# A change to a kernel

A Trainium2 kernel in Tile. Each change is traced through the code before it is run; then its result is given, and at the end why.

## The inputs

From the reference program:

~~~python
D_MODEL = 2048
BATCH = 1
SEQ = 512
DEPTH = 1
DEC_BATCH = 1
DEC_SEQ = 64
PAST_LEN = 1024
CHUNK = 64
GDN_HEADS = 16
GDN_DK = 128
GDN_DV = 128
GDN_WIDTH = GDN_HEADS * GDN_DV
CONV_W = 4
CONV_CH = 2 * GDN_HEADS * GDN_DK + GDN_WIDTH
ATT_HEADS = 16
KV_HEADS = 2
HEAD_DIM = 128
ATT_WIDTH = ATT_HEADS * HEAD_DIM
IDX_HEADS = 16
IDX_DIM = 64
TOPK_MAX = 256
Q_BLOCK = 128
REL_BUCKETS = 32
REL_MAX_DIST = 128
EPS = 1e-6
IN_SIZES = (CONV_CH, GDN_WIDTH, GDN_HEADS, GDN_HEADS,
            ATT_WIDTH, KV_HEADS * HEAD_DIM, KV_HEADS * HEAD_DIM, ATT_WIDTH,
            IDX_HEADS * IDX_DIM, IDX_DIM, IDX_HEADS,
            D_MODEL, D_MODEL)
IN_DIM = sum(IN_SIZES)
kernel_name = 'hybrid_gdn_dsa_stream_step'
_drawn_inputs = setup_inputs
def setup_inputs(seed: int = 0) -> dict:
    key = jax.random.key(seed)
    ks = jax.random.split(key, 24)
    f32 = jnp.float32
    def nrm(k, shape, s):
        return jax.random.normal(k, shape, f32) * s
    dt = jnp.exp(jax.random.uniform(ks[15], (DEPTH, GDN_HEADS), f32, math.log(1e-3), math.log(1e-1)))
    return {
        'x_prompt': nrm(ks[0], (BATCH, SEQ, D_MODEL), 1.0),
        'x_sample': nrm(ks[1], (DEC_BATCH, DEC_SEQ, D_MODEL), 1.0),
        'c_prompt': nrm(ks[2], (BATCH, D_MODEL), 1.0),
        'c_sample': nrm(ks[3], (DEC_BATCH, D_MODEL), 1.0),
        'cache_k': nrm(ks[4], (DEPTH, DEC_BATCH, PAST_LEN, KV_HEADS, HEAD_DIM), 1.0),
        'cache_v': nrm(ks[5], (DEPTH, DEC_BATCH, PAST_LEN, KV_HEADS, HEAD_DIM), 1.0),
        'cache_idx_k': nrm(ks[6], (DEPTH, DEC_BATCH, PAST_LEN, IDX_DIM), 1.0),
        'state_gdn': nrm(ks[7], (DEPTH, DEC_BATCH, GDN_HEADS, GDN_DK, GDN_DV), 0.1),
        'state_conv': nrm(ks[8], (DEPTH, DEC_BATCH, CONV_W - 1, CONV_CH), 1.0),
        'norm_w': 1.0 + nrm(ks[9], (DEPTH, D_MODEL), 0.02),
        'w_ada': nrm(ks[10], (DEPTH, D_MODEL, 3 * D_MODEL), 0.5 * D_MODEL ** -0.5),
        'b_ada': nrm(ks[11], (DEPTH, 3 * D_MODEL), 0.02),
        'w_in': nrm(ks[12], (DEPTH, D_MODEL, IN_DIM), D_MODEL ** -0.5),
        'w_conv': nrm(ks[13], (DEPTH, CONV_W, CONV_CH), CONV_W ** -0.5),
        'a_log': jnp.log(jax.random.uniform(ks[14], (DEPTH, GDN_HEADS), f32, 1.0, 16.0)),
        'dt_bias': dt + jnp.log(-jnp.expm1(-dt)),
        'gdn_norm_w': 1.0 + nrm(ks[16], (DEPTH, GDN_DV), 0.02),
        'w_branch_a': nrm(ks[17], (DEPTH, GDN_WIDTH, D_MODEL), GDN_WIDTH ** -0.5),
        'w_branch_b': nrm(ks[18], (DEPTH, ATT_WIDTH, D_MODEL), ATT_WIDTH ** -0.5),
        'w_out': nrm(ks[19], (DEPTH, D_MODEL, D_MODEL), D_MODEL ** -0.5),
        'rel_bias': nrm(ks[20], (REL_BUCKETS, ATT_HEADS), 0.5),
        'final_norm_w': 1.0 + nrm(ks[21], (D_MODEL,), 0.02),
    }
def setup_inputs(seed=0):
    import zlib
    import numpy as np
    out = dict(_drawn_inputs(seed))
    spreads = {}
    factors = {'cache_k': 6.431,
     'cache_v': 5.317,
     'cache_idx_k': 6.13,
     'gdn_norm_w': 8.0,
     'rel_bias': 7.501,
     'final_norm_w': 2.764}
    for name, (base, spread) in spreads.items():
        noise = np.random.default_rng([zlib.crc32(name.encode()), seed]).standard_normal(out[name].shape)
        drawn = base * np.exp(spread * noise) if base else spread * noise
        out[name] = __import__('jax').numpy.asarray(drawn.astype(out[name].dtype))
    for name, factor in factors.items():
        out[name] = (out[name] * factor).astype(out[name].dtype)
    return out
~~~

## The kernel

This version passes the check below. Parts that the changes do not touch are left out, as marked.

~~~python
import math
from contextlib import ExitStack
import concourse.bass as bass
import concourse.tile as tile
from concourse import mybir
F32 = mybir.dt.float32
F32R = mybir.dt.float32r
I32 = mybir.dt.int32
AF = mybir.ActivationFunctionType
ALU = mybir.AluOpType
AX = mybir.AxisListType
PSUM = bass.MemoryType.PSUM
DRAM = bass.MemoryType.DRAM
D = 2048
KO = 16
TP = 512
TS = 64
T = 576
TX = 579
# ... lines 20 to 42 left out
class Plan:
# ... lines 44 to 46 left out
        self.ready, self.by = {}, {}
# ... lines 48 to 50 left out
        self.held, self.users, self.last, self.banks = {}, {}, {}, {}
# ... lines 52 to 95 left out
    def spawn(self, gen):
        t = Task(gen)
        t.due = self.pe
        self.tasks.append(t)
# ... lines 100 to 142 left out
        self.held[key] = self.held.get(key, 0) + 1
# ... lines 144 to 149 left out
    def use(self, key, task):
        self.users.setdefault(key, []).append(task)
        return task
    def wait(self, *ts):
        while not all(t.done for t in ts):
            yield 200
class Kern(Plan):
# ... lines 157 to 193 left out
    def two(self, g, hi, lo):
        self.A.activation(hi, g, AF.Copy)
        self.V.tensor_tensor(lo, g, hi.bitcast(F32), op=ALU.subtract)
    def add(self, name, srcs, act, epi, pre=None):
        self.stream.append(dict(name=name, srcs=srcs, act=act, epi=epi, pre=pre))
    def win(self, name, c, epi, pre=None, n=128):
        self.add(name, [(self.i["w_in"][0], c, n)], lambda: self.h, epi, pre)
    def load(self, n):
        if n >= len(self.stream):
            return
        d = self.stream[n]
        m = d["m"] = sum(w for _, _, w in d["srcs"])
        raw = d["raw"] = self.wp.tile([128, 2048], F32, tag="wraw", name=f"wraw{n}")
        r3 = raw[:, :KO * m].rearrange("p (k m) -> p k m", m=m)
        at = 0
        for src, c, w in d["srcs"]:
            self.S.dma_start(r3[:, :, at:at + w], src[:, c:c + w].rearrange("(k p) m -> p k m", p=128))
            at += w
    def split(self, n, q, of=4):
# ... lines 213 to 215 left out
        if q == 0:
            d["hi"] = self.wp.tile([128, 2048], F32R, tag="whi", name=f"whi{n}")
            d["lo"] = self.wp.tile([128, 2048], F32R, tag="wlo", name=f"wlo{n}")
        w = KO * d["m"] // of
        s = slice(w * q, w * q + w)
        self.A.activation(d["hi"][:, s], d["raw"][:, s], AF.Copy)
        self.G.tensor_tensor(d["lo"][:, s], d["raw"][:, s], d["hi"][:, s].bitcast(F32), op=ALU.subtract)
    def half(self, n, s, ps, ks, hook=None):
        d = self.stream[n]
        m = d["m"]
        hi = d["hi"][:, :KO * m].rearrange("p (k m) -> p k m", m=m)
        lo = d["lo"][:, :KO * m].rearrange("p (k m) -> p k m", m=m)
# ... lines 228 to 230 left out
        for k in ks:
            for w, x in ((hi, ah), (hi, al), (lo, ah)):
# ... lines 233 to 237 left out
    def run_tile(self, n):
# ... lines 239 to 244 left out
        def hook1(i):
            if i == 10:
                self.load(n + 3)
# ... lines 248 to 251 left out
    def consts(self, ctx):
# ... lines 253 to 261 left out
        self.px = ctx.enter_context(tc.tile_pool(name="px", bufs=2, space=PSUM))
        self.pc = ctx.enter_context(tc.tile_pool(name="pc", bufs=2, space=PSUM))
        self.po = ctx.enter_context(tc.tile_pool(name="po", bufs=1, space=PSUM))
        self.dp = ctx.enter_context(tc.tile_pool(name="dp", bufs=1, space=DRAM))
        dt = self.dp.tile
        self.d_g = dt([16, TX], F32, name="d_g")
        self.d_kT = dt([2, 128, T], F32, name="d_kT")
        self.d_v = dt([T, 256], F32, name="d_v")
        self.d_oa = dt([H, 128, T], F32, name="d_oa")
        self.d_gb = dt([H, 128, T], F32, name="d_gb")
        self.d_t = dt([2, KO, 128, T], F32, name="d_t")
        self.d_ya = dt([KO, 128, T], F32, name="d_ya")
        self.d_F = dt([16, 128, 384], F32, name="d_F")
    def tr(self, name):
        return self.bank(self.px, "tr", 2, name)
    def tp(self, name):
        return self.bank(self.pc, "pc", 2, name)
    def now(self, gen):
        try:
            while True:
                c = next(gen)
                self.pe += c
        except StopIteration as e:
            return e.value
    def rows_load(self, pool, parts, name, q):
        n = sum(p.shape[0] for p in parts)
        r = pool.tile([n, 128], F32, name="rows" + name, bufs=1)
        at = 0
        for p in parts:
            q.dma_start(r[at:at + p.shape[0], :], p)
            at += p.shape[0]
        return r
    def rows_T(self, r, out, scale=None):
        n = r.shape[0]
        ps = self.now(self.tr("rowsps"))
        self.T32(ps[:, :n], r)
        if scale is None:
            self.V.tensor_copy(out, ps[:, :n])
        else:
            self.V.tensor_scalar(out, ps[:, :n], scale, None, op0=ALU.mult)
    def small_vectors(self, pool, rows):
        cp, V, A = self.cp, self.V, self.A
        ra, w0, w1, s0, s1 = rows
        v = cp.tile([128, 65], F32, name="veca")
        self.rows_T(ra, v)
        self.nw, self.bada, self.gnw = v[:, 0:16], v[:, 16:64], v[:, 64:65]
        self.cw = cp.tile([128, 4, 48], F32, name="cw")
        f = self.cw.rearrange("p a b -> p (a b)")
        self.rows_T(w0, f[:, 0:96], 0.5)
        self.rows_T(w1, f[:, 96:192], 0.5)
        self.cst = cp.tile([128, 3, 48], F32, name="cst")
        f = self.cst.rearrange("p a b -> p (a b)")
        self.rows_T(s0, f[:, 0:96])
        self.rows_T(s1, f[:, 96:144])
        self.newc = cp.tile([128, 6, 48], F32, name="newc")
    def c_vectors(self, pool, cr):
        V, A = self.V, self.A
        ct = pool.tile([32, 128], F32, name="ctanh", bufs=1)
        A.activation(ct, cr, AF.Tanh, scale=0.5)
        V.scalar_tensor_tensor(ct, ct, 1.0, cr, op0=ALU.add, op1=ALU.mult)
        V.tensor_scalar(ct, ct, 0.5, None, op0=ALU.mult)
        ps = self.now(self.tr("cps"))
        self.T32(ps[:, :32], ct)
        self.cs = self.cp.tile([128, KO, 2], F32, name="cs")
        V.tensor_copy(self.cs, ps[:, :32].rearrange("p (s k) -> p k s", s=2))
        c4 = pool.tile([128, KO, 4], F32R, name="c4", bufs=1)
        self.two(self.cs, c4[:, :, 0:2], c4[:, :, 2:4])
        return c4
    def start(self, ctx, hctx):
        nc, tc, i, A, V, G, S = self.nc, self.tc, self.i, self.A, self.V, self.G, self.S
        hp = hctx.enter_context(tc.tile_pool(name="hp", bufs=1))
        hh = hp.tile([128, KO, T], F32R, name="hh")
        hl = hp.tile([128, KO, T], F32R, name="hl")
        self.h = (hh, hl)
        self.wp = ctx.enter_context(tc.tile_pool(name="wp", bufs=2, side="right"))
        r = lambda a: a.rearrange("o (n p) -> (o n) p", p=128)
        with tc.tile_pool(name="x0", bufs=2, side="right", reuse_waits="tile") as xp:
            cr = self.rows_load(xp, [r(i["c_prompt"]), r(i["c_sample"])], "c", S)
            order = [(g, w, c) for g in range(4) for w in range(2) for c in range(KO)]
            raws = {}
            def load(n):
# ... lines 343 to 351 stand in the diff
            for t in range(5):
                n = 128 if t < 4 else 64
                x = xp.tile([128, D], F32, name=f"x{t}", bufs=1)
                src = i["x_prompt"][0, 128 * t:128 * t + 128, :] if t < 4 else i["x_sample"][0]
                xs.append((x, src, n))
            w = i["w_conv"].rearrange("o j (n p) -> (o j n) p", p=128)
            s = i["state_conv"].rearrange("l b j (n p) -> (l b j n) p", p=128)
            rows = [self.rows_load(xp, [r(i["norm_w"]), r(i["b_ada"]), i["gdn_norm_w"]], "a", A),
                    self.rows_load(xp, [w[0:96]], "w0", A), self.rows_load(xp, [w[96:192]], "w1", A),
                    self.rows_load(xp, [s[0:96]], "s0", A), self.rows_load(xp, [s[96:144]], "s1", A)]
            A.dma_start(self.tri, i["k_tri"])
            A.dma_start(self.mE, i["k_mask"])
            A.dma_start(self.diag, i["k_diag"])
            ss = xp.tile([128, 5], F32, name="ss", bufs=1)
            V.memset(ss, 1.0)
            s16 = xp.tile([128, 5, 16], F32, name="s16", bufs=1)
# ... lines 368 to 374 stand in the diff
                else:
                    A.activation(scr[:n, :512], a, AF.Square)
                V.tensor_reduce(s16[:n, t, 4 * q:4 * q + 4], scr[:n, :512].rearrange("p (a b) -> p a b", b=128), axis=AX.X, op=ALU.add)
            def norm():
                for t in range(5):
                    n = 128 if t < 4 else 64
                    V.tensor_reduce(ss[:n, t:t + 1], s16[:n, t, :], axis=AX.X, op=ALU.add)
                V.tensor_scalar(ss, ss, 1.0 / D, EPS, op0=ALU.mult, op1=ALU.add)
                rs = self.rsqrt(xp, ss, [128, 5], "rx")
                for t in range(5):
# ... lines 385 to 391 stand in the diff
                    for j in range(4):
                        self.T32(ps[:, 4 * j:4 * j + 4], row[:, 128 * j:128 * j + 128])
                    m = mod[g, w] = xp.tile([128, 4, 2], F32, tag=f"mod{w}", name=f"mod{g}{w}")
                    v = ps[:, 0:16].rearrange("p (a b) -> p a b", b=4)
                    b = self.bada[:, 16 * w + 4 * g:16 * w + 4 * g + 4]
                    V.tensor_tensor(m, v[:, :, 0:2], b.unsqueeze(2).to_broadcast([128, 4, 2]), op=ALU.add)
                    V.tensor_tensor(m, m, v[:, :, 2:4], op=ALU.add)
                    if w:
                        V.scalar_tensor_tensor(m, m, 1.0, self.nw[:, 4 * g:4 * g + 4].unsqueeze(2).to_broadcast([128, 4, 2]),
                                               op0=ALU.add, op1=ALU.mult)
                return f
            def feature(g, j):
                def f():
                    k = 4 * g + j
                    sh, a = mod[g, 0], mod[g, 1]
                    ps, ps2 = self.now(self.bank(self.px, "tr", 2, f"xT{k}", 2))
                    for t in range(4):
# ... lines 409 to 415 stand in the diff
                            A.activation(hh[:, k, :], h, AF.Copy)
# ... lines 417 to 425 stand in the diff
            pss = [self.pm.tile([128, 512], F32, tag="mm", name=f"mmp{x}") for x in range(3)]
            pss.append(self.po.tile([128, 512], F32, tag="po", name="mmp3"))
            todo = [(t, q) for t in range(5) for q in range(4)]
            late, todo_f, after, budget = [], [], [], 0
# ... lines 430 to 440 stand in the diff
                else:
# ... lines 442 to 448 stand in the diff
                    xs[n // 4] = x
                if todo and n >= 7 + 4 * todo[0][0]:
                    square(*todo.pop(0))
                if n == 10:
                    self.small_vectors(xp, rows)
                if n == 29:
                    norm()
                if n in (20, 26):
                    self.load((n - 20) // 6)
                if 32 <= n < 48 and n % 2 == 0:
                    self.split((n - 32) // 8, (n - 32) // 2 % 4)
                if n == 52:
                    self.load(2)
                if c == 0:
                    acc[w] = self.now(self.tp(f"ada{g}{w}"))
                for j, ww in enumerate((hi, lo)):
                    self.mm(acc[w][:4, :], c4[:, c, :], ww, start=c == 0 and j == 0, stop=c == KO - 1 and j == 1)
                budget = min(budget + 330, 760)
                while n >= 48 and budget > 0 and fill:
                    budget -= 380
                    fill.pop(0)()
                for f in late:
                    f()
                late = []
                if todo_f and n % 3 == 0:
                    todo_f.pop(0)()
                if c == KO - 1:
                    late.append(fin(g, w))
                    if w:
                        for j in range(4):
# ... lines 479 to 488 stand in the diff
    def misc_epi(self, ps, s):
        sl = slice(288 * s, 288 * s + 288)
        if s == 0:
            self.mT = self.p1.tile([128, T], F32, name="mT", bufs=1)
        self.A.activation(self.mT[:112, sl], ps[:112, :288], AF.Copy)
        self.V.tensor_copy(self.kiT[64:128, sl], ps[:64, :288])
        if s == 1:
            self.misc_task = self.spawn(self.misc())
    def misc(self):
        i, o, p, A, V, G, mT = self.i, self.o, self.p1, self.A, self.V, self.G, self.mT
        cp = self.cp
        yield [mT]
        V.tensor_copy(self.kiT[0:64, 0:T], mT[0:64, :])
        mt = p.tile([128, 5, 112], F32, name="mt", bufs=1)
        G.memset(mt[64:128, 4, :], 0.0)
        pt = yield from self.tr("mtp")
        for t in range(4):
            self.T32(pt[:, 112 * t:112 * t + 112], mT[:112, 128 * t:128 * t + 128])
        V.tensor_copy(mt[:, 0:4, :].rearrange("p a b -> p (a b)"), pt[:, :448])
        pt = yield from self.tr("mtp2")
        self.T32(pt[:64, :112], mT[:112, TP:T])
        V.tensor_copy(mt[:64, 4, :], pt[:64, :112])
        dtb = p.tile([128, 2, 16], F32, name="dtb", bufs=1)
        self.S.dma_start(dtb[:, 0, :], i["dt_bias"].partition_broadcast(128).rearrange("p a b -> p (a b)"))
        self.S.dma_start(dtb[:, 1, :], i["a_log"].partition_broadcast(128).rearrange("p a b -> p (a b)"))
        yield [mt]
        self.S.dma_start(o["new_idx_k_prompt"].rearrange("l b (t p) c -> p (l b t) c", p=128), mt[:, 0:4, 0:64])
        self.S.dma_start(o["new_idx_k_sample"].rearrange("l b p c -> p (l b) c"), mt[:64, 4:5, 0:64])
        V.tensor_scalar(self.wi, mt[:, 0:4, 64:80], 1.0 / 32, None, op0=ALU.mult)
        v = mt[:64, 4, 64:80].rearrange("p (a b) -> p a b", b=2)
        for s in range(2):
            V.tensor_scalar(self.wis[64 * s:64 * s + 64, :], v[:, :, s], 1.0 / 32, None, op0=ALU.mult)
        sh = [128, 5, 16]
        beta = self.beta
        A.activation(beta, mt[:, :, 80:96], AF.Tanh, scale=0.5)
        V.tensor_scalar(beta, beta, 0.5, 0.5, op0=ALU.mult, op1=ALU.add)
        yield [dtb]
        ea = p.tile([128, 16], F32, name="ea", bufs=1)
        A.activation(ea, dtb[:, 1, :], AF.Exp)
        x = p.tile(sh, F32, name="sx", bufs=1)
        V.tensor_tensor(x, mt[:, :, 96:112], dtb[:, 0, :].unsqueeze(1).to_broadcast(sh), op=ALU.add)
        e = p.tile(sh, F32, name="se", bufs=1)
        nx = p.tile(sh, F32, name="snx", bufs=1)
        V.tensor_scalar(nx, x, -1.0, None, op0=ALU.mult)
        V.tensor_tensor(e, x, nx, op=ALU.min)
        yield [e]
        A.activation(e, e, AF.Exp)
        yield [e]
        u = p.tile(sh, F32, name="su", bufs=1)
        V.tensor_scalar(u, e, 1.0, None, op0=ALU.add)
        ln = p.tile(sh, F32, name="sln", bufs=1)
        yield [u]
        A.activation(ln, u, AF.Ln)
        z = p.tile(sh, F32, name="sz", bufs=1)
        yield [ln]
        V.tensor_scalar(u, u, -1.0, None, op0=ALU.add)
        V.tensor_scalar(z, u, 0.0, None, op0=ALU.is_equal)
        V.tensor_tensor(u, u, z, op=ALU.add)
        V.reciprocal(u, u)
        V.tensor_tensor(u, u, ln, op=ALU.mult)
        V.tensor_tensor(u, u, z, op=ALU.add)
        V.tensor_tensor(e, e, u, op=ALU.mult)
        V.scalar_tensor_tensor(x, x, 0.0, e, op0=ALU.max, op1=ALU.add)
        g = p.tile(sh, F32, name="g", bufs=1)
        V.scalar_tensor_tensor(g, x, -1.0, ea.unsqueeze(1).to_broadcast(sh), op0=ALU.mult, op1=ALU.mult)
        yield [g]
        gc = self.gc
        gl = p.tile(sh, F32, name="gl", bufs=1)
        for j, dst in ((0, gc), (1, gl)):
            pt = yield from self.tr(f"gcp{j}")
            for t in range(5):
                self.mm(pt[:, 16 * t:16 * t + 16], self.tri[:, j, :], g[:, t, :])
            V.tensor_copy(dst.rearrange("p a b -> p (a b)"), pt[:, :80])
        yield [gl]
        gr = p.tile([16, TX], F32, name="gr", bufs=1)
        G.memset(gr[:, TP:TP + 3], 0.0)
        pt = yield from self.tr("grp")
        for t in range(4):
            self.mm(pt[:16, 128 * t:128 * t + 128], g[:, t, :], self.tri[:, 0, :])
        V.tensor_copy(gr[:, :TP], pt[:16, :])
# ... lines 569 to 577 left out
    def cache_idx(self):
# ... lines 579 to 584 left out
        for g in range(2):
# ... lines 586 to 588 left out
            self.V.tensor_copy(self.kiT[:, T + 512 * g:T + 512 * g + 512], pt)
            yield None
    def kv_epi(self, which, n):
        def epi(ps, s):
            if s == 0:
                self.room("kvT", 2)
                self.kvT[which, n] = self.p1.tile([128, T], F32, tag="kvT", name=f"kvT{which}{n}")
# ... lines 596 to 600 left out
    def kv(self, which, n, kT):
# ... lines 602 to 614 left out
        self.T32(pt[:64, :128], kT[:, TP:T])
        V.tensor_copy(tok[:64, 4, 128 * n:128 * n + 128], pt[:64, :128])
        yield [tok]
        if n == 1:
            if which == "v":
                self.S.dma_start(self.d_v[0:TP].rearrange("(t p) c -> p t c", p=128), tok[:, 0:4, :])
                self.S.dma_start(self.d_v[TP:T], tok[:64, 4, :])
            self.S.dma_start(o[f"new_{which}_prompt"].rearrange("l b (t p) n c -> p (l b t) (n c)", p=128), tok[:, 0:4, :])
            self.S.dma_start(o[f"new_{which}_sample"].rearrange("l b p n c -> p (l b) (n c)"), tok[:64, 4:5, :])
    def qi_epi(self, m):
        def epi(ps, s):
# ... lines 626 to 630 left out
            else:
# ... lines 632 to 636 left out
                self.score_tasks.append(self.use("qi", self.spawn(self.score(m, self.qi, qs))))
        return epi
    def score(self, m, qi, qs):
# ... lines 640 to 646 left out
        for s in range(2):
            R = slice(64 * s, 64 * s + 64)
            for t in (3, 2, 1):
                nk = 128 * t + 128
                units.append((qi[R, 128 * t:128 * t + 128], self.kiT[R, :nk], nk, accs[t],
                              self.wi[:, t, 2 * m + s:2 * m + s + 1], m == 0 and s == 0))
        for a, b, at in ((T, T + 512, 0), (T + 512, T + 1024, 512), (TP, T, 1024)):
            units.append((qs, self.kiT[:, a:b], b - a, acs[:, at:at + b - a], self.wis[:, m:m + 1], m == 0))
        yield [qi, qs]
        last = []
        for n, (q, k, w, acc, sc, first) in enumerate(units):
# ... lines 658 to 667 left out
            last.append(r)
# ... lines 669 to 826 left out
    def front_q(self, st):
# ... lines 828 to 830 left out
        sq = p.tile([128, TX], F32, tag="th", name=f"sq{h}", bufs=1)
        A.activation(sq, Q, AF.Square)
# ... lines 833 to 835 left out
        yield [sq]
        pss = yield from self.tp(f"pss{h}")
        for t in range(5):
            a, n = (128 * t, 128) if t < 4 else (515, 64)
            self.mm(pss[:n, t:t + 1], sq[:, a:a + n], self.ones)
# ... lines 841 to 914 left out
    def scan(self, st):
# ... lines 916 to 963 left out
        for t in range(5):
            n = 128 if t < 4 else 64
            scr = p.tile([128, 128], F32, tag="scr", name=f"scr{h}{t}", bufs=1)
            A.activation(scr[:n], ot[:n, t, :], AF.Square, accum_out=os[:n, t:t + 1])
# ... lines 968 to 979 left out
        oT = p.tile([128, T], F32, tag="oT", name=f"oT{h}", bufs=1)
# ... lines 981 to 1041 left out
    def kv_load(self, n):
        i, p, S = self.i, self.p3, self.S
        KT = p.tile([128, T], F32, tag="KT", name=f"KT{n}", bufs=1)
# ... lines 1045 to 1047 left out
        S.dma_start(V[:64, 12, :], self.d_v[TP:T, 128 * n:128 * n + 128])
# ... lines 1049 to 1117 left out
    def attend_sample(self, m):
# ... lines 1119 to 1121 left out
        at = [self.att[2 * m], self.att[2 * m + 1]]
# ... lines 1123 to 1129 left out
        for g, (k, n, n0) in enumerate(((KC[:, 0:512], 512, 512), (KC[:, 512:1024], 512, 384), (KT[:, TP:T], 64, 0))):
# ... lines 1131 to 1196 left out
    def zb_epi(self, h):
        def epi(ps, s):
            p, a = self.p3, self.att[h]
            if s == 0:
                a["zt"] = p.tile([128, T], F32, tag="zt", name=f"zt{h}", bufs=4)
            self.silu2(p, ps, s, a["zt"], f"b{h}")
            if s == 1:
# ... lines 1204 to 1207 left out
                a["gb"] = p.tile([128, T], F32, tag="gb", name=f"gb{h}", bufs=3)
                a["task"] = self.spawn(self.attend(a))
        return epi
    def gate_epi(self, b, j):
        def epi(ps, s):
            if s == 0:
                self.room(self.gpool(), 2)
                self.gth = self.gpool().tile([128, T], F32, tag="gth", name=f"gth{b}{j}")
# ... lines 1216 to 1223 left out
    def gate_vectors(self):
        V, G, p, i = self.V, self.G, self.p4, self.i
        chunks = [(g, kc) for g in range(4) for kc in range(4)]
        raws = {}
        def load(n):
            if n < 16:
                g, kc = chunks[n]
                col = 4096 + 512 * g
                raws[n] = p.tile([128, 2048], F32, tag="gada", name=f"gada{n}", bufs=2)
                self.S.dma_start(raws[n].rearrange("p (k m) -> p k m", m=512),
                                 i["w_ada"][0, kc * 512:(kc + 1) * 512, col:col + 512].rearrange("(k p) m -> p k m", p=128))
        load(0)
        load(1)
        for n, (g, kc) in enumerate(chunks):
            if kc == 0:
                acc = [p.tile([128, 512], F32, tag=f"gacc{s}", name=f"gacc{s}{g}") for s in range(2)]
            yield [raws[n]]
            for k in range(4):
                for s in range(2):
                    w = raws[n][:, 512 * k:512 * k + 512]
# ... lines 1244 to 1249 left out
            load(n + 2)
# ... lines 1251 to 1259 left out
    def za_epi(self, h):
        def epi(ps, s):
            p = self.p5
            if s == 0:
                self.room("za", 1)
                self.oa = p.tile([128, T], F32, tag="oa", name=f"oa{h}")
                self.S.dma_start(self.oa, self.d_oa[h])
                self.zt = p.tile([128, T], F32, tag="zt5", name=f"zta{h}", bufs=1)
# ... lines 1268 to 1276 left out
    def ya_pre(self, j):
        def pre():
            self.room("br", 2)
            self.ta = self.p6.tile([128, T], F32, tag="oa", name=f"ta{j}")
# ... lines 1281 to 1290 left out
    def load_gb(self):
        for h in range(H):
            t = self.p6.tile([128, T], F32, tag="gbl", name=f"gbl{h}")
# ... lines 1294 to 1297 left out
    def yb_pre(self, j):
        def pre():
# ... lines 1300 to 1303 left out
            self.tb = self.p6.tile([128, T], F32, tag="oa", name=f"tb{j}")
            self.S.dma_start(self.tb, self.d_t[1, j])
            self.yl = self.p6.tile([128, T], F32, tag="gbl", name=f"yl{j}")
# ... lines 1307 to 1325 left out
    def wo_epi(self, j):
        def epi(ps, s):
            A, p = self.A, self.p8
            if s == 0:
                self.room("og", 2)
                self.og = p.tile([128, T], F32, tag="og", name=f"og{j}")
# ... lines 1332 to 1337 left out
    def out_cols(self, j, g):
# ... lines 1339 to 1349 left out
        for t in range(5):
            n = 128 if t < 4 else 64
            scr = p.tile([128, 128], F32, tag="fscr", name=f"fscr{j}{t}")
            A.activation(scr[:n], x[:n, t, c], AF.Square, accum_out=self.sq[:n, t, j:j + 1])
    def finish(self):
        V, A, G, p, o, x = self.V, self.A, self.G, self.p8, self.o, self.x
        ss = p.tile([128, 5], F32, name="ssf", bufs=1)
        V.tensor_reduce(ss, self.sq, axis=AX.X, op=ALU.add)
# ... lines 1358 to 1432 left out
    def open_ga(self):
# ... lines 1434 to 1436 left out
        self.ga = [p.tile([128, KO, T], F32R, name=f"ga{s}") for s in range(2)]
        self.c5, self.p5 = self.pool("p5", side="left")
    def open_branch(self):
# ... lines 1440 to 1444 left out
        self.gb = [p.tile([128, KO, T], F32R, name=f"gb{s}") for s in range(2)]
        self.gb_task = self.spawn(self.load_gb())
        self.ya_pre(0)()
    def close_ga(self):
        self.cga.close()
        self.cmg, p = self.pool("mp", bufs=1)
        self.mg = [p.tile([128, KO, T], F32R, name=f"mg{s}") for s in range(2)]
    def open_final(self):
# ... lines 1453 to 1462 left out
        self.sq = p.tile([128, 5, KO], F32, name="sqf", bufs=1)
        self.V.memset(self.sq[64:128, 4, :], 1.0)
    def run(self):
        tc = self.tc
        with ExitStack() as ctx:
# ... lines 1468 to 1487 left out
            self.kiT = p.tile([128, T + PAST], F32, name="kiT", bufs=1)
            self.qss = []
            for b in range(2):
                q = p.tile([128, 128], F32, name=f"qss{b}", bufs=1)
                self.G.memset(q, 0.0)
                self.qss.append(q)
            self.cache_task = self.spawn(self.cache_idx())
            self.split(2, 0, 1)
            self.load(3)
# ... lines 1497 to 1499 left out
            self.load(4)
# ... lines 1501 to 1511 left out
    same = (t[:, None] // 64) == (t[None, :] // 64)
# ... lines 1513 to 1557 left out
~~~

## The check

Each version is built for the chip and then run in the instruction-level simulator with its race detector on. The run must end, and the outputs must be finite and agree with the reference within bounds. A version can fail by a data race, a semaphore race, a deadlock, NaN or inf, wrong values, a read of memory that it has not written, or a refusal by the build. The simulator fills memory that was never written with NaN and refuses most reads of bytes that still belong to an earlier tile. Tile gives a tile its slot at its first write; tiles of one tag take their slots in the order in which the code first writes them, while other ready work may be reordered; a deadlock over slots is found when the kernel is built. The race detector takes semaphore waits and drains, with what follows from them, as order. Queue order serves between TensorE's matmuls and transposes, except in the row-tile case below; on another engine it does not order a compute instruction's write after an earlier compute instruction's read, whatever the distance. It also counts as data races, when nothing orders them, two engines on one PSUM bank and 32-partition quadrant, reads included; two matmuls from different row tiles of one tiling mode into one bank and quadrant; and two Pool instructions in which different Q7 cores both read or both write the same 16 partitions, the cores being counted from each operand's start partition. A wait on an engine's compute instruction covers its earlier compute instructions. Most reads of SBUF or PSUM bytes last written under another tensor's name are refused, padding included.

## Change 1, to the kernel above

~~~diff
--- before.py
+++ after.py
@@ -343,9 +343,9 @@
                 if n < len(order):
                     g, w, c = order[n]
                     col = 2048 * w + 512 * g
-                    raws[n] = xp.tile([128, 512], F32, tag="ada", name=f"wa{n}", bufs=8)
+                    raws[n] = xp.tile([128, 512], F32, tag="ada", name=f"wa{n}", bufs=6)
                     S.dma_start(raws[n], i["w_ada"][0, 128 * c:128 * c + 128, col:col + 512])
-            for n in range(8):
+            for n in range(6):
                 load(n)
             c4 = self.c_vectors(xp, cr)
             xs = []
@@ -368,7 +368,7 @@
             fill, acc, mod = [], {}, {}
             def square(t, q):
                 n = 128 if t < 4 else 64
-                scr = xp.tile([128, T], F32, tag="ht", name=f"sq{t}{q}")
+                scr = xp.tile([128, T], F32, tag="ht", name=f"sq{t}{q}", bufs=3)
                 a = xs[t][:n, 512 * q:512 * q + 512]
                 if t % 2:
                     G.tensor_tensor(scr[:n, :512], a, a, op=ALU.mult)
@@ -385,7 +385,7 @@
                     n = 128 if t < 4 else 64
                     V.tensor_scalar(xs[t][:n], xs[t][:n], rs[:n, t:t + 1], None, op0=ALU.mult)
             def fin(g, w):
-                row = xp.tile([4, T], F32, tag="ht", name=f"row{g}{w}")
+                row = xp.tile([4, T], F32, tag="ht", name=f"row{g}{w}", bufs=3)
                 V.tensor_copy(row[:, :512], acc[w][:4, :])
                 def f():
                     ps = self.now(self.tr(f"adaT{g}{w}"))
@@ -409,7 +409,7 @@
                         self.T32(ps[:, 128 * t:128 * t + 128], xs[t][:, 128 * k:128 * k + 128])
                     self.T32(ps2[:, :64], xs[4][:64, 128 * k:128 * k + 128])
                     def f1():
-                        h = xp.tile([128, T], F32, tag="ht", name=f"h{k}")
+                        h = xp.tile([128, T], F32, tag="ht", name=f"h{k}", bufs=3)
                         V.tensor_scalar(h[:, :TP], ps, a[:, j, 0:1], sh[:, j, 0:1], op0=ALU.mult, op1=ALU.add)
                         V.tensor_scalar(h[:, TP:], ps2[:, :64], a[:, j, 1:2], sh[:, j, 1:2], op0=ALU.mult, op1=ALU.add)
                         def f2():
@@ -417,9 +417,9 @@
                             def f3():
                                 V.tensor_tensor(hl[:, k, :], h, hh[:, k, :].bitcast(F32), op=ALU.subtract)
                                 fill.extend(product(x, k) for x in range(4))
-                            after.append(f3)
-                        after.append(f2)
-                    after.append(f1)
+                            after.append((1, f3))
+                        after.append((1, f2))
+                    after.append((0, f1))
                 return f
             def product(x, k):
                 return lambda: self.half(x // 2, x % 2, pss[x], [k])
@@ -430,11 +430,14 @@
             def run_after():
                 now = list(after)
                 after.clear()
-                for f in now:
-                    f()
+                for d, f in now:
+                    if d:
+                        after.append((d - 1, f))
+                    else:
+                        f()
             for n, (g, w, c) in enumerate(order):
-                hi = xp.tile([128, 512], F32R, tag="adah", name=f"wah{n}", bufs=3)
-                lo = xp.tile([128, 512], F32R, tag="adal", name=f"wal{n}", bufs=3)
+                hi = xp.tile([128, 512], F32R, tag="adah", name=f"wah{n}", bufs=4)
+                lo = xp.tile([128, 512], F32R, tag="adal", name=f"wal{n}", bufs=4)
                 raw = raws.pop(n)
                 if n % 8 == 7:
                     V.tensor_copy(hi, raw)
@@ -442,7 +445,7 @@
                     A.activation(hi, raw, AF.Copy)
                 (G if n % 4 == 1 else V).tensor_tensor(lo, raw, hi.bitcast(F32), op=ALU.subtract)
                 run_after()
-                load(n + 8)
+                load(n + 6)
                 if n % 4 == 0 and n < 20:
                     x, src, m = xs[n // 4]
                     S.dma_start(x[:m], src)
@@ -479,10 +482,12 @@
                             todo_f.append(feature(g, j))
             for f in late:
                 f()
+            n = 0
             while todo_f or after:
                 run_after()
-                if todo_f:
+                if todo_f and n % 2 == 0:
                     todo_f.pop(0)()
+                n += 1
             for f in fill:
                 f()
         return pss
~~~

### Trace

1. The diff, hunk by hunk.
 - Hunk 1: tag `ada` ([128,512] F32, pool `xp`) goes from 8 to 6 buffers, with the prologue `for n in range(6)`.
 - Hunks 2, 3 and 4: tag `ht` ([.,576] F32) goes from the pool default 2 to 3, at `square`, `fin` and `f1`.
 - Hunk 5: entries of `after` become pairs, `(0, f1)`, `(1, f2)` and `(1, f3)`.
 - Hunk 6: `run_after` defers entries with d > 0; tags `adah` and `adal` go from 3 to 4.
 - Hunk 7: `load(n + 8)` becomes `load(n + 6)`.
 - Hunk 8: the tail loop pops a feature only on even `n`.

2. The `ada` ring. The prologue loads 0 to 5. Trip 0 pops raw 0, reads it for `hi` and `lo`, then `load(6)` takes the slot of raw 0. Trip 60 loads 66 after the reads of 60. At trip 121, `load(127)` is the last, and `if n < len(order)` stops trip 122 onward. Does any trip pop a key that was never loaded? Trip n was loaded at trip n-6 or in the prologue, so `raws.pop(n)` always finds it. Six tiles are live at most, and the seventh is written after the last read of the oldest in program order. No cycle of slots arises.

3. `adah` and `adal`. Each `hi` and `lo` pair is written and consumed by the two matmuls of the same trip. Four slots only lengthen the ring. With `G if n % 4 == 1`, Pool's `lo` writes now always fall in one slot (1, 5, 9 ...). Its readers are TensorE instructions, and Tile places the release wait. Pool operands start at partition 0 and span 128, so each core keeps its own partitions. This closes.

4. The delays in `run_after`. Take a feature popped in trip n.
 - It appends `(0, f1)`. Trip n+1 runs `f1`, which appends `(1, f2)` to the list already cleared, so it is not run in the same call.
 - Trip n+2 turns it into `(0, f2)`, and trip n+3 runs `f2`, which appends `(1, f3)`.
 - Trip n+4 decrements that and trip n+5 runs `f3`.
 So an `h` tile is written at n+1 and last read at n+5. Previously the last read came at n+3. Iterating over `now`, a copy, keeps the loop safe while `after` grows.

5. Do three `ht` slots suffice in the main loop? `order` runs g, then w, then c, so `w == 1` ends at n = 31, 63, 95 and 127. The features of g=0 are popped at 33, 36, 39 and 42. Their `h` tiles live 34 to 38, 37 to 41, 40 to 44 and 43 to 47: two at once. Those of g=1 are popped at 66, 69, 72 and 75, the last `h` living 76 to 80. Those of g=2 are popped at 96, 99, 102 and 105, the last living 106 to 110.

6. Rows in the same tag. `late.append(fin(g, w))` writes `row` at once, at n = 15, 31, 47, 63, 79, 95, 111 and 127, and the returned closure reads it in the next trip.
 - At 47, `f3` has already run in `run_after`, earlier in the trip, so only the row is live.
 - At 79, the `h` of 76 to 80 and the row are live: two tiles.
 - At 111, nothing else is live.
 `square` tiles (from n = 7, one per trip, finished by trip 26) are consumed inside the call. The maximum is two, so three slots never force a wait on a reader written later in program order.

7. Tail loop. After trip 127 the late closure makes `mod[3,1]`, consuming the row. The local n restarts at 0.
 - n=0: pop feature 12. n=1: `f1` of 12.
 - n=2: `f2` of 12 is decremented, pop 13. n=3: `f2` of 12, `f1` of 13.
 - n=4: decrements, pop 14. n=5: `f3` of 12, `f2` of 13, `f1` of 14, in that list order.
 - n=6: pop 15. n=7: `f3` of 13, `f2` of 14, `f1` of 15.
 - n=9: `f3` of 14, `f2` of 15. n=10: decrement only. n=11: `f3` of 15.
 The `h` of 14 is written after the last read of 12, so two or three are live. `while todo_f or after` keeps the loop running on deferral-only trips, and the loop ends after n=11. No feature is lost.

8. Does reassigning `n` break a closure? `square` and `norm` set their own `n`, `load(n)` has a parameter, and `fin`, `feature` and `product` do not use it. The new name `d` is local to `run_after`. This closes.

9. PSUM tag `tr`, two banks in `px`. A feature takes both (`ps`, `ps2`), and their only readers are in `f1`. In the main loop `f1` still runs in the very next `run_after`, before `late` closures ask for a bank. In the tail, feature 13 is popped at n=2, after `f1` of 12 at n=1. The deferral applies only to `f2` and `f3`, which read SBUF, so no bank is held longer. The body of `bank` is left out, but the order of its calls relative to `f1` does not change.

10. Who writes `hh` and `hl` before the products? `f2` writes `hh[:, k]`, `f3` writes `hl[:, k]` and only then extends `fill`. A product is issued after both. `fill` is drained only from n >= 48, while the split weights finish at n = 46. The `f3` calls keep ascending k, so k = 0 remains first and 15 last in each `pss` accumulation. The final `for f in fill` comes after the `f3` of 15. The accumulation values do not change.

11. `mod0` and `mod1`, two buffers each. `f1` is the last reader of `mod[g, *]` and its main-loop trips do not move. `mod[2,0]` is written at trip 80, and the last `f1` of g=1 is at 76; `mod[3,1]` reuses the slot of g=1. No hold arises.

12. SBUF bytes per partition. Growth is `ht` +2304, `adah` and `adal` +4096, `ada` -4096: net +2304.
 - `hh` and `hl`: 2 x 36864 = 73728. `wp`: 6 x 8192 = 49152.
 - `x0` pool: `ada` 12288, `adah` and `adal` 16384, `ht` 6912, x tiles 40960, six row tiles 3072, `ctanh` and `c4` 768, `ss`, `s16`, `mod` and rsqrt scratch about 700, together about 81080.
 The sum is about 203960. The Trainium skill's SBUF page gives 224 - 16 = about 208 KiB usable, leaving about 8900 for constants. Printed ones (`veca` 260, `cw` 768, `cst` 576, `newc` 1152, `cs` 128) take about 2.9 KB. `tri`, `mE`, `diag` and the rest are allocated in left-out lines, so the total cannot be closed. Roughly 6 KB remains for them, and a handful of 128-column F32 tiles fits.

13. Same-engine reuse of `h` slots. `f3` reads `h` on VectorE and a later `f1` writes that slot on VectorE, while `f2` reads on ScalarE. Queue order alone would not serve, but both are accessors of a Tile tile, whose release depends on all accessors and becomes semaphore waits. The longer distance removes nothing from that dependency.

14. Weighing. The riskiest new access is the write of a third `h` while older ones await `f3`. `bufs=3` at all three `ht` sites, with `f3` listed before the newer `f1`, closes it. The remaining risk is the 2304-byte growth against unseen constants. The forecast is a pass.

Verdict before the run: it passes the check (chance of passing: 87 in 100).

### Result

The version passed the check.

## Why change 1 passed

A near version deadlocked:

~~~text
DeadlockException: Deadlock detected!
Tile wraw4_1814 (needed by I-1815, InstDMACopy from kernel.py::36) is waiting for a slot of tag 'wraw' of pool 'wp' (bufs=2); all of that tag's slots are held by wraw2_813, wraw3_1804.
Tile xT15_0_1718 (needed by I-1720, InstMatmult from kernel.py::180) is waiting for a slot of tag 'tr' of pool 'px' (bufs=2); all of that tag's slots are held by xT14_0_1707, xT14_1_1708.
Tile h14_1715 (needed by I-1716, InstTensorScalarPtr from kernel.py::36) is waiting for a slot of tag 'ht' of pool 'x0' (bufs=2); all of that tag's slots are held by h12_1694, h13_1704.
[cut]
~~~

From that version to this one:

~~~diff
--- before.py
+++ after.py
@@ -369,5 +369,5 @@
             def square(t, q):
                 n = 128 if t < 4 else 64
-                scr = xp.tile([128, T], F32, tag="ht", name=f"sq{t}{q}")
+                scr = xp.tile([128, T], F32, tag="ht", name=f"sq{t}{q}", bufs=3)
                 a = xs[t][:n, 512 * q:512 * q + 512]
                 if t % 2:
@@ -386,5 +386,5 @@
                     V.tensor_scalar(xs[t][:n], xs[t][:n], rs[:n, t:t + 1], None, op0=ALU.mult)
             def fin(g, w):
-                row = xp.tile([4, T], F32, tag="ht", name=f"row{g}{w}")
+                row = xp.tile([4, T], F32, tag="ht", name=f"row{g}{w}", bufs=3)
                 V.tensor_copy(row[:, :512], acc[w][:4, :])
                 def f():
@@ -410,5 +410,5 @@
                     self.T32(ps2[:, :64], xs[4][:64, 128 * k:128 * k + 128])
                     def f1():
-                        h = xp.tile([128, T], F32, tag="ht", name=f"h{k}")
+                        h = xp.tile([128, T], F32, tag="ht", name=f"h{k}", bufs=3)
                         V.tensor_scalar(h[:, :TP], ps, a[:, j, 0:1], sh[:, j, 0:1], op0=ALU.mult, op1=ALU.add)
                         V.tensor_scalar(h[:, TP:], ps2[:, :64], a[:, j, 1:2], sh[:, j, 1:2], op0=ALU.mult, op1=ALU.add)
@@ -483,8 +483,10 @@
             for f in late:
                 f()
+            n = 0
             while todo_f or after:
                 run_after()
-                if todo_f:
+                if todo_f and n % 2 == 0:
                     todo_f.pop(0)()
+                n += 1
             for f in fill:
                 f()
~~~

The riskiest place is the tail loop, where `h` tiles must be released before newer ones need their slots. An `h` is written by `f1` one trip after its feature is popped, and last read by `f3` four trips after that.

The near version popped a feature every trip, so `f1` of 12, 13, 14 and 15 fell at trips 1 to 4, while `f3` of 12 came only at trip 5. `h14` is first written at trip 3, with `h12` and `h13` still awaiting later readers. The message says this: `h14_1715` waits on tag `ht` (bufs=2), held by `h12_1694` and `h13_1704`. `xT15_0_1718` then waits for the banks that the blocked `f1` of 14 would free; the `wraw4_1814` wait is likely downstream.

With `if todo_f and n % 2 == 0`, pops fall at 0, 2, 4, 6 and `f1` at 1, 3, 5, 7. At trip 5 the list runs `f3` of 12, `f2` of 13, then `f1` of 14, so at most two `h` are live. `bufs=3` without that line would still fail by count: `h15` at trip 4 would be a fourth live tile (not run). The deciding rule, from the code and message: a slot is freed only after the old tile's last reader, which must not be written after the waiting first write where it depends on that write or on work behind it, or where their engine issues in the written order.

On a chip. No chip run of this version is shown, and a pass in the simulator leaves that open.

The trace in hindsight. The forecast was right. Step 7 decided it: it ran the tail by hand and placed `f3` of 12 before `f1` of 14.

Step 7 is false in "two or three are live": by its own schedule never more than two `h` tiles are. Step 14 is false in "the write of a third `h` while older ones await `f3`": only one older `h` awaits `f3` when a new one is written. Its credit to `bufs=3` misses the `n % 2 == 0` pop, which is what protects the tail.

Step 12 rested on left-out constants and step 9 on the left-out body of `bank`; the pass settles that the space fits the build and that the banks do not deadlock.

To carry over. When a change lengthens the delay between a tile's first write and its last read in a software pipeline, recount live tiles in the drain loop as well as the main loop, because a faster issue pace there can need more slots than the tag has.
